# A change to a kernel

A Trainium2 kernel in raw Bass. Each change is traced through the code before it is run; then its result is given, and at the end why.

## The inputs

From the reference program:

~~~python
D_MODEL = 1024
BATCH = 1
SEQ = 512
DEPTH = 1
CHUNK = 64
N_META = 16
Q_BLOCK = 128
EPS = 1e-6
ROPE_THETA = 10000.0
CONV_W = 256
CONV_K = 3
MLA_HEADS = 8
QK_NOPE = 64
QK_ROPE = 32
QK_HEAD = QK_NOPE + QK_ROPE
V_HEAD = 64
MLA_W = MLA_HEADS * V_HEAD
Q_RANK = 256
KV_RANK = 128
RET_HEADS = 4
RET_HEAD = 64
RET_W = RET_HEADS * RET_HEAD
D_MIX = CONV_W + MLA_W + RET_W
IN_SPLITS = (CONV_W, CONV_W, CONV_W, CONV_W, Q_RANK, KV_RANK, QK_ROPE, MLA_W, RET_W, RET_W, RET_W, RET_W)
D_IN = int(np.sum(IN_SPLITS))
IN_OFFSETS = tuple(int(o) for o in np.cumsum(IN_SPLITS)[:-1])
MIX_WIDTH = D_MODEL
ATTN_WIDTH = MIX_WIDTH // 2
CONV_WIDTH = MIX_WIDTH - ATTN_WIDTH
HEAD_DIM = 64
N_HEADS = ATTN_WIDTH // HEAD_DIM
DILATED_PATTERNS = ((128, 1), (512, 4), (2048, 16))
CONV_KERNEL = 31
N_EXPERTS = 16
CAPACITY_FACTOR = 2
D_FF_EXPERT = 2816
NEG_INF = -1e30
IN_COLS = 3 * ATTN_WIDTH + 2 * CONV_WIDTH
_drawn_inputs = setup_inputs
def setup_inputs(seed=0):
    out = dict(first_inputs(seed))
    for name, value in second_inputs(seed + 1).items():
        if name != "x":
            out[name + "_2"] = value
    return out
def setup_inputs(seed=0):
    import zlib
    import numpy as np
    out = dict(_drawn_inputs(seed))
    spreads = {}
    factors = {'conv_b': 5.803,
     'q_a_norm': 8.0,
     'kv_a_norm': 6.714,
     'q_norm': 8.0,
     'k_norm': 8.0,
     'ret_norm': 3.117,
     'norm1_g_2': 4.703,
     'q_norm_g_2': 8.0,
     'k_norm_g_2': 8.0,
     'conv_dw_b_2': 5.858,
     'conv_ln_g_2': 13.539,
     'conv_ln_b_2': 8.0,
     'norm2_g_2': 4.129}
    for name, (base, spread) in spreads.items():
        noise = np.random.default_rng([zlib.crc32(name.encode()), seed]).standard_normal(out[name].shape)
        drawn = base * np.exp(spread * noise) if base else spread * noise
        out[name] = __import__('jax').numpy.asarray(drawn.astype(out[name].dtype))
    for name, factor in factors.items():
        out[name] = (out[name] * factor).astype(out[name].dtype)
    return out
~~~

## The kernel

This version passes the check below. Parts that the changes do not touch are left out, as marked.

~~~python
from contextlib import ExitStack
import numpy as np
import concourse.bass as bass
from concourse import mybir
F32 = mybir.dt.float32
U32 = mybir.dt.uint32
ALU = mybir.AluOpType
ACT = mybir.ActivationFunctionType
AX = mybir.AxisListType
P = 128
D = 1024
KD = D // P
S = 512
NT = S // P
META = 16
LT = S + META
# ... lines 17 to 19 left out
QH, NOPE, ROPE, VH, MH = 96, 64, 32, 64, 8
# ... lines 21 to 24 left out
SH, CG_W = 4, 32
# ... lines 26 to 28 left out
VTAPS = SH * (NQ - NPE) - 1
CW = S + SH * NQ
RW = S + SH * (NQ - 1)
E, CAP, FF = 16, 64, 2816
FH = FF // 2
FJ = FH // P
# ... lines 35 to 44 stand in the diff
PAIRS = SLOTS // 2
PRE = KD // 2 - 1
FIRST_ORDER = [0, 2, 1, 3]
CHUNKS = 24
RH2 = FJ * D
W2_AT = 2 * FF
WS = SLOTS * FF
YT2_AT = WS - KD * S
WSLOT = KD * 544
XOFF = WS + 2 * WSLOT
PRE_AT = XOFF + NT * D
SMALL = PRE_AT + FF
TURNS = [2, 3, 1, 0]
PRM = {}
def _prm_layout():
    at = 0
# ... lines 61 to 70 left out
    at = 0
# ... lines 72 to 85 left out
        self.arena, self.at, self.end = arena, at, end
# ... lines 87 to 91 left out
class Own:
    def __init__(self, eng, sem):
        self.eng, self.sem, self.n = eng, sem, 0
    def __call__(self, ins):
        ins.then_inc(self.sem, 1)
# ... lines 97 to 100 left out
def build(nc, x, meta, wd, w_uq, w_ukv, w_router, w1, w3, w2, prm, ident_d, tab_d, iota_d, mask_d, out):
    with ExitStack() as ctx:
        A = ctx.enter_context(nc.sbuf_tensor("arena", [P, TOTAL], F32))
        PS = ctx.enter_context(nc.psum_tensor("PS", [P, 8, 512], F32))
# ... lines 105 to 107 left out
        X = A[:, XOFF:XOFF + NT * D].rearrange("p (t d) -> p t d", t=NT)
        sm = Carve(A, SMALL, TOTAL)
        ident = sm(P)
        prm_s = sm(NPRM)
        wr = sm(KD * E).rearrange("p (k e) -> p k e", k=KD)
# ... lines 113 to 128 left out
        def prm_c(name, i=0, n=1):
            a, _ = PRM[name]
# ... lines 131 to 166 left out
        KT = c1(MH * LT).rearrange("p (h c) -> p h c", h=MH)
        rq_a, rq_b = (c1(4 * 32).rearrange("p (t c) -> p t c", t=4) for _ in range(2))
        rk_a, rk_b = (c1(5 * 32).rearrange("p (t c) -> p t c", t=5) for _ in range(2))
        RT1, RT2 = c1(512), c1(512)
        SCR = c1(1024)
        SD = [A[:, QK0:QK0 + 1792], BUFA[:, 0:1792], A[:, c1.at - 2048:c1.at - 256], A[:, BUFA_AT + 1792:BUFA_AT + 3584]]
# ... lines 173 to 195 left out
        QT2, KT2 = (c2(4 * S).rearrange("p (j c) -> p j c", j=4) for _ in range(2))
        SM = [A[:, 512 * i:512 * (i + 1)] for i in range(6)]
        PT2 = c2(1024).rearrange("p (f c) -> p f c", f=2)
        tq_a, tq_b, tk_a, tk_b = (c2(4 * 64).rearrange("p (t c) -> p t c", t=4) for _ in range(4))
# ... lines 200 to 203 left out
        RG += [c2(RW) for _ in range(2)]
        DWD = [PT2.rearrange("p f c -> p (f c)"), c2(1024), U2f[:, 0:1024], U2f[:, 1024:2048]]
        LSQ = U2f.rearrange("p (b c) -> p b c", b=4)
        RING = [A[:, i * 2 * FF:(i + 1) * 2 * FF] for i in range(PAIRS)]
        PRE_IN = [A[:, WS:WS + FF], A[:, PRE_AT:PRE_AT + FF]]
        W2R = A[:, W2_AT:W2_AT + 2 * RH2].rearrange("p (h j c) -> p h j c", h=2, j=FJ)
# ... lines 210 to 212 left out
        HHJ = HH.rearrange("p (c j) -> p j c", j=FJ)
        HT = ca(FJ * P).rearrange("p (j c) -> p j c", j=FJ)
# ... lines 215 to 217 left out
        G = cb(S)
        XE = cb(KD * CAP).rearrange("p (k c) -> p k c", k=KD)
        JUNK = A[:, cb_g:cb_g + D]
        YE = cb(512)
# ... lines 222 to 228 left out
        AFF, AEX = (cb(NT * E).rearrange("p (t e) -> p t e", t=NT) for _ in range(2))
# ... lines 230 to 233 left out
        names = """cst_in prm_in tab_in gp_ready ustat u_ready ut_psum ut_ready lat_psum sq_ready lat_ready stat_psum lat_exp
        lat_rstd rv_psum sil_psum sil_done qk_psum qk_evac ms_ready ms_exp q_ready k_ready qT_psum
        kT_psum qT_evac kT_evac e_psum e_free rr_ready rrT_psum rrT_evac sil_exp sil_one sil_sig f_psum cc_evac cx_done cz_done
        conv_y rs_psum ret_s ro_psum ro_sq ro_ms ro_v ro_exp yr_ready rv_evac s_psum nm_ready p_done pt_psum
        pt_evac ptm_evac ps_ready pv_psum yo_free op_psum xo_done
        dwd_ready dtap_done tap_done conv_psum f2_psum b_exp cu_done z_psum z_sq z_ms z_rs z_free zr_ready zT_psum zT_evac v_evac s2_psum nm2_ready
# ... lines 240 to 246 stand in the diff
        rg_in = [sem(f"rg_in{b}") for b in range(4)]
        ring_in = [sem(f"ring_in{i}") for i in range(PAIRS)]
        tail_in = [sem(f"tail_in{i}") for i in range(2)]
        pre_in = [sem(f"pre_in{i}") for i in range(2)]
        half_in = x_in[0:4]
        def place(m, first):
# ... lines 253 to 258 stand in the diff
            ws_level.append(level[g % 2])
        released = {0: ("lat_psum", 4), 1: ("sil_psum", 2), 2: ("e_psum", 5), 3: ("sil_psum", 6), 4: ("f_psum", 4),
                    5: ("f_psum", 8), 6: ("op_psum", 7), 7: ("op_psum", 8), 8: ("f2_psum", 4), 9: ("f2_psum", 8),
                    10: ("z_psum", 4), 11: ("z_psum", 8), 12: ("z_psum", 12)}
        def group(g):
            n = sum(c for _, c in GROUPS[g][1])
# ... lines 265 to 280 left out
        def _(sp):
            def load_group(g):
                if g >= 2:
                    name, v = released[g - 2]
                    sp.wait_ge(s[name], v)
                at = 0
                for c, n in GROUPS[g][1]:
                    sp.dma_start(group(g)[:, :, at:at + n],
                                 wd[GROUPS[g][0]].rearrange("(k p) c -> p k c", p=P)[:, :, c:c + n]).then_inc(ws_in[g % 2], 16)
                    at += n
            sp.dma_start(X[:, 0, :], x[0:P, :]).then_inc(x_in[0], 16)
            sp.dma_start(ident, ident_d).then_inc(s["cst_in"], 16)
            for t in range(1, NT):
                if t == NT - 1:
                    load_group(0)
                sp.dma_start(X[:, t, :], x[t * P:(t + 1) * P, :]).then_inc(x_in[t], 16)
                if t == 1:
                    sp.dma_start(prm_s, prm).then_inc(s["prm_in"], 16)
            sp.dma_start(XM[0:META, :], meta).then_inc(x_in[4], 16)
            sp.dma_start(tab, tab_d).then_inc(s["tab_in"], 16)
            load_group(1)
            sp.dma_start(UPW[:, 0:1536].rearrange("p (k c) -> p k c", k=2), w_uq.rearrange("(k p) c -> p k c", p=P)).then_inc(s["tab_in"], 16)
            sp.dma_start(UPW[:, 1536:2560], w_ukv).then_inc(s["tab_in"], 16)
            sp.dma_start(wr, w_router.rearrange("(k p) e -> p k e", p=P)).then_inc(s["tab_in"], 16)
            sp.dma_start(iota, iota_d).then_inc(s["tab_in"], 16)
            sp.dma_start(QT[QH:QH + NT], mask_d[:, 0:S].unsqueeze(1).to_broadcast([NT, MH, S])).then_inc(s["tab_in"], 16)
            sp.dma_start(KT[QH:QH + NT], mask_d[:, S:S + LT].unsqueeze(1).to_broadcast([NT, MH, LT])).then_inc(s["tab_in"], 16)
            def spread(b):
                sp.wait_ge(s["gp_ready"], 3)
                sp.wait_ge(s["cu_done"], b + 1)
                for i in range(4):
                    for d in range(SH):
                        sp.dma_start(RG[4 * b + i][CG_W * d:CG_W * (d + 1), :],
# ... lines 314 to 321 left out
            sp.wait_ge(s["yt2_evac"], 4)
            sp.wait_ge(s["y2_done"], 4)
            w1v = w1.rearrange("e (p k) f -> e p (k f)", p=P)
            w3v = w3.rearrange("e (p k) f -> e p (k f)", p=P)
            w2v = w2.rearrange("e (h p j) d -> e h p (j d)", h=2, p=P)
            def pair(e, m):
                if m < 4:
                    w, at = w1v[e], m
                elif m < 8:
                    w, at = w3v[e], m - 4
# ... lines 332 to 337 stand in the diff
                    if first and m == PRE:
                        sp.dma_start(PRE_IN[1], pair(0, m)[:, FF:2 * FF]).then_inc(pre_in[1], 16)
                        continue
                    if first and i == PAIRS - 1:
                        sp.wait_ge(s["op2_psum"], 8)
                        sp.dma_start(PRE_IN[0], pair(0, PRE)[:, 0:FF]).then_inc(pre_in[0], 16)
                    if first and i >= PAIRS:
                        read = 2 * [q for q in range(CHUNKS // 2) if q != PRE][i - PAIRS]
                        for f in range(2):
                            sp.wait_ge(s["ring_used"], read + f + 1)
                            sp.dma_start(RING[i % PAIRS][:, f * FF:(f + 1) * FF], pair(0, m)[:, f * FF:(f + 1) * FF]).then_inc(ring_in[i % PAIRS], 16)
# ... lines 349 to 372 stand in the diff
            gp.memset(ones, 1.0)
            gp.memset(eps, EPS)
            gp.memset(stat, 1.0)
            gp.memset(rstd, 1.0)
            gp.memset(var, 1.0)
# ... lines 378 to 390 left out
            gp.tensor_scalar(REP[0:META, :].rearrange("p (h m) -> p h m", h=MH), ident[0:META, 0:META].unsqueeze(1).to_broadcast([META, MH, META]),
# ... lines 392 to 412 left out
            def add_blocks(src, ready):
                for j in range(1, 4):
                    gp.wait_ge(s[ready], j + 1)
                    i = gp.tensor_tensor(LA, src[:, 0, :] if j == 1 else LA, src[:, j, :], ALU.add)
# ... lines 417 to 420 left out
            for b in range(4):
                gp.wait_ge(s["dtap_done"], b + 1)
                for j in range(DVT, VTAPS):
# ... lines 424 to 426 left out
                    i = gp.tensor_tensor(CA[:, b, :], CA[:, b, :], LA, ALU.add)
# ... lines 428 to 436 left out
        def _(act):
            own = Own(act, s["act_own"])
# ... lines 439 to 444 left out
            for t in range(5):
                _, n = toks(t)
                src = X[:, t, :] if t < NT else XM[0:META, :]
# ... lines 448 to 455 left out
            def rv_out(t):
                _, n = toks(t)
                act.wait_ge(s["rv_psum"], t + 1)
                act.activation(KR[0:n, t, :], PS[0:n, t % 2, 0:32], ACT.Copy)
                act.activation(RV[0:n, t * 256:(t + 1) * 256], PS[0:n, t % 2, 32:288], ACT.Copy).then_inc(s["rv_evac"], 1)
# ... lines 461 to 471 left out
            def evac(t):
                _, n = toks(t)
# ... lines 474 to 488 left out
            def head_stats(t):
                _, n = toks(t)
# ... lines 491 to 501 left out
            def rrT_out(t):
# ... lines 503 to 507 left out
                act.activation(RKT[:, :, c:c + n], ps[:, 2:4, 0:n], ACT.Copy).then_inc(s["rrT_evac"], 1)
# ... lines 509 to 532 left out
            def conv_copy(b):
                act.wait_ge(s["f_psum"], 5 + 2 * b)
                act.activation(CU1[:, b, :].rearrange("p (h c) -> p h c", h=2), PS[:, 2:4, 0:LH], ACT.Copy).then_inc(s["cc_evac"], 1)
# ... lines 536 to 555 left out
            def pt_out(n):
# ... lines 557 to 560 left out
                act.activation(PT[n % 2][:, :, 0:c], PS[:, 4:6, 0:c], ACT.Copy).then_inc(s["pt_evac"], 1)
# ... lines 562 to 613 left out
            def v_out(t):
                act.wait_ge(s["z_psum"], 2 * NT + 1 + t)
                act.activation(V2[:, t * 512:(t + 1) * 512], PS[:, 4 + t % 4, :], ACT.Copy).then_inc(s["v_evac"], 1)
# ... lines 617 to 625 left out
            def pt2_out(n):
# ... lines 627 to 629 left out
                act.activation(PT2, PS[:, 4:6, :], ACT.Copy).then_inc(s["pt2_evA"], 1)
            def yt2_out(t):
                act.wait_ge(s["pv2_psum"], 4 * (t + 1))
                act.activation(YT2[:, 0:4, t * P:(t + 1) * P], PS[:, 7 - t % 2, :].rearrange("p (j c) -> p j c", j=4), ACT.Copy)\
# ... lines 634 to 644 left out
            def h2n_out(t):
                act.activation(H2N[:, t, :].rearrange("p (k q) -> p k q", k=KD), X[:, t, :].rearrange("p (q k) -> p k q", k=KD), ACT.Copy, scale=rstd[:, t:t + 1]).then_inc(s["h2n_ready"], 1)
            for t in range(NT):
# ... lines 648 to 651 left out
                own(act.activation(JUNK, X[:, t, :], ACT.Square, accum_out=stat[:, t:t + 1]))
# ... lines 653 to 655 left out
                act.activation(AEX[:, t, :], PS[:, 7, t * E:(t + 1) * E], ACT.Exp, scale=rstd[:, t:t + 1], bias=NMX[:, t:t + 1],
# ... lines 657 to 659 left out
            def gather_copy(e, halves):
                w = 512 // halves
                for a in range(halves):
                    act.wait_ge(s["gx_psum"], 2 * e + (a + 1) * (3 - halves))
                    act.activation(XT[:, a * w:(a + 1) * w], PS[:, 7 - a, 0:w], ACT.Copy).then_inc(s["xt_ready"], 3 - halves)
            def expert(e, first, last_one):
                act.wait_ge(s["ring_used"], e * CHUNKS + KD)
                if not first:
                    act.wait_ge(s["hh_done"], e)
                act.activation(S1, PF[:, 0:FH], ACT.Silu).then_inc(s["s1_done"], 1)
                if not last_one:
                    gather_copy(e + 1, 1)
# ... lines 672 to 680 stand in the diff
                expert(e, False, False)
            expert(E - 1, False, True)
        @block.vector
        def _(dve):
            own = Own(dve, s["dve_own"])
            def refine(y, sums, inv_n, have_v=None, signal=None):
                n, w = y.shape
                v, a = var[0:n, 0:w], newt[0:n, 0:w]
                if have_v is None:
                    own(dve.tensor_scalar(v, sums, inv_n, EPS, ALU.mult, ALU.add))
# ... lines 691 to 694 left out
                i = dve.scalar_tensor_tensor(y, a, 1.5, y, ALU.add, ALU.mult)
# ... lines 696 to 702 left out
            def rows(ap, h):
# ... lines 704 to 706 left out
            for t in range(6):
                if t < 5:
                    _, n = toks(t)
                    dve.wait_ge(s["ustat"], t + 1)
                    refine(rstd[0:n, t:t + 1], stat[0:n, t:t + 1], 1.0 / D)
                    dve.tensor_scalar(DIAG[t % 2][0:n, 0:n], ident[0:n, 0:n], rstd[0:n, t:t + 1], None, ALU.mult).then_inc(s["u_ready"], 1)
# ... lines 713 to 722 left out
            for b in range(4):
# ... lines 724 to 726 left out
                elif b == 2:
# ... lines 728 to 732 left out
            own(dve.tensor_scalar(var[:, 0:4], PS[:, 7, 32:36], 1.0 / 256, EPS, ALU.mult, ALU.add))
            own(dve.tensor_scalar(var[:, 4:8], PS[:, 7, 36:40], 1.0 / 128, EPS, ALU.mult, ALU.add))
            own(dve.tensor_scalar(var[0:META, 8:9], PS[0:META, 7, 40:41], 1.0 / 128, EPS, ALU.mult, ALU.add))
# ... lines 736 to 740 left out
            own(dve.tensor_reduce(krs, KRQ, AX.X, ALU.add))
# ... lines 742 to 746 left out
            own(dve.tensor_tensor(KRG, KRQ, KRT, ALU.add))
            def silu(e, z, dst):
                own(dve.tensor_scalar(e, e, 1.0, None, ALU.add))
# ... lines 750 to 753 left out
            def reduce_heads(t):
                _, n = toks(t)
# ... lines 756 to 763 left out
                dve.tensor_scalar(m[0:n, 8:16], m[0:n, 8:16], krs[0:n, t:t + 1], None, ALU.add).then_inc(s["ms_ready"], 1)
            def apply_heads(t):
                _, n = toks(t)
# ... lines 767 to 771 left out
                if t < NT:
# ... lines 773 to 785 left out
                    dve.tensor_tensor(q[:, :, 64:96], t1, t2, ALU.add).then_inc(s["q_ready"], 1)
                k = KTOK[t % 2][0:n, :].rearrange("p (h c) -> p h c", h=MH)
                own(dve.tensor_tensor(k[:, :, 0:NOPE], k[:, :, 0:NOPE], bc(r[0:n, 8:16], NOPE), ALU.mult))
                dve.tensor_tensor(k[:, :, 64:96], rows(KRG[0:n, t, :], MH), bc(r[0:n, 8:16], ROPE), ALU.mult).then_inc(s["k_ready"], 1)
            def kT_out(t):
                _, n = toks(t)
# ... lines 792 to 797 left out
            def rotate(t):
                _, n = toks(t)
# ... lines 800 to 811 left out
                dve.tensor_tensor(t2[:, :, 32:64], src[:, :, 0:32], rows(rss[0:n, t, 32:64], h), ALU.mult).then_inc(s["e_free"], 1)
                dve.wait_ge(s["e_free"], t + 1)
                own.settle()
                dve.tensor_tensor(t1, t1, t2, ALU.add).then_inc(s["rr_ready"], 1)
            def silu_one(i, e):
                dve.wait_ge(s["sil_exp"], i + 1)
                dve.tensor_scalar(e, e, 1.0e18, 1.0, ALU.min, ALU.add).then_inc(s["sil_one"], 1)
# ... lines 819 to 833 left out
            def ret_decay(i):
                h, b = 2 * (i // 10) + i % 2, i // 2 % 5
                dve.wait_ge(s["rs_psum"], i + 1)
                if b < NT:
                    n = S - b * P
                    o = [0, 512, 896, 1152][b]
                    ins = dve.tensor_tensor(SD[h][:, o:o + n], PS[:, i % 2, 0:n], dec[:, h, 0:n], ALU.mult)
                else:
                    ins = dve.tensor_tensor(SD[h][0:META, 1280:1792], PS[0:META, i % 2, :], dec[0:META, h, META:LT], ALU.mult)
                ins.then_inc(s["ret_s"], 1)
# ... lines 844 to 854 left out
            def ret_var(j):
                dve.wait_ge(s["ro_ms"], j + 1)
                dve.tensor_scalar(RVAR[j], PS[:, j, :], EPS, None, ALU.add).then_inc(s["ro_v"], 1)
# ... lines 858 to 904 left out
            def row_max(i):
# ... lines 906 to 910 left out
                dve.tensor_reduce(nmax[:, i % 4:i % 4 + 1], PF[:, b * 512:b * 512 + n], AX.X, ALU.max, negate=True).then_inc(s["nm_ready"], 1)
# ... lines 912 to 951 left out
            def residual(q):
                t, n = TURNS[q // 2], q % 2
                dve.wait_ge(s["op_psum"], q + 1)
                xs = X[:, t, n * 512:(n + 1) * 512]
                dve.tensor_tensor(xs, xs, PS[:, out_bank(q), :], ALU.add).then_inc(s["xo_done"], 1)
            def norm_row(k):
# ... lines 958 to 960 left out
                dve.tensor_scalar(U2[k % 2], X[:, t, :], rstd[:, t:t + 1], None, ALU.mult).then_inc(s["u_ready"], 1)
# ... lines 962 to 996 left out
            def ln_affine(j):
# ... lines 998 to 1001 left out
                dve.tensor_scalar(CA[:, j, :], CA[:, j, :], prm_c("lng", j), prm_c("lnb", j), ALU.mult, ALU.add).then_inc(s["ly_ready"], 1)
            def ln_one(j):
                dve.wait_ge(s["sil_exp"], 9 + j)
                dve.tensor_scalar(SCB[j % 2], SCB[j % 2], 1.0e18, 1.0, ALU.min, ALU.add).then_inc(s["sil_one"], 1)
# ... lines 1006 to 1009 left out
            for i in range(2 * NT):
# ... lines 1011 to 1015 left out
                dve.tensor_reduce(ms[i % 2][:, 0:8], XSQ.rearrange("p (h c) -> p h c", h=H2), AX.X, ALU.add).then_inc(s["z_ms"], 1)
# ... lines 1017 to 1031 left out
                dve.tensor_tensor(t1, t1, t2, ALU.add).then_inc(s["zr_ready"], 1)
                if i == 0:
                    taps(3)
                if i < 4:
                    dve.wait_ge(s["tap_done"], i + 1)
                    dve.wait_ge(s["conv_psum"], i + 1)
                    dve.tensor_tensor(CA[:, i, :], CA[:, i, :], PS[:, 2 + i % 2, :], ALU.add).then_inc(s["cv_done"], 1)
# ... lines 1039 to 1043 left out
                if i == 6:
                    dve.wait_ge(s["var_psum"], 1)
                    dve.tensor_scalar(LV, PS[:, 3, :], EPS, None, ALU.add).then_inc(s["lv_ready"], 1)
# ... lines 1047 to 1058 left out
            def row_max2(i):
# ... lines 1060 to 1065 left out
                dve.tensor_tensor_reduce(out=SM[i % 6], in0=PS[:, 2 * (i // 2 % 2) + i % 2, :], in1=cm[:, S - P - t * P:2 * S - P - t * P], scale=-1.0,
                                         scalar=3.0e38, op0=ALU.add, op1=ALU.min, accum_out=nmax[:, i % 4:i % 4 + 1]).then_inc(s["nm2_ready"], 1)
            def norm_p2(n):
# ... lines 1069 to 1072 left out
                for f in range(2):
                    p = SM[(2 * n + f) % 6]
                    ins = dve.tensor_scalar(p, p, li[:, f:f + 1], None, ALU.mult)
                ins.then_inc(s["ps2_ready"], 1)
# ... lines 1077 to 1081 left out
            def residual2(i):
                t, n = i // 2, i % 2
                dve.wait_ge(s["op2_psum"], i + 1)
                xs = X[:, t, n * 512:(n + 1) * 512]
                dve.tensor_tensor(xs, xs, PS[:, (i - 1) % 4 if i else 7, :], ALU.add).then_inc(s["xo2_done"], 1)
# ... lines 1087 to 1117 left out
            def count_last_tile(e, bank, value):
                m = (NT - 1) * P
                count(NT - 1, 0, bank, 0, m, ALU.is_ge, value, YE)
                for t in range(NT - 1):
                    count(t, 3, bank, m, S, ALU.is_gt, value, XT[:, t * P:])
                count(NT - 1, 1, bank, m, S, ALU.is_gt, value, YE[:, m:])
                count_equal(NT - 1, bank, value, XT[:, m:]).then_inc(s["cnt_done"], 1)
                dve.wait_ge(s["cnt_done"], e + 1)
                dve.tensor_reduce(RANK, CNT, AX.X, ALU.add).then_inc(s["rank_done"], 1)
# ... lines 1127 to 1129 left out
            for t in range(NT):
# ... lines 1131 to 1144 left out
                if t == NT - 1:
                    dve.wait_ge(s["abT_psum"], NT - 1)
                    dve.wait_ge(s["aff_ready"], NT - 1)
                    count_early(0, 6, AFF[:, :, 0:1], YE), own(count_early(1, 6, AFF[:, :, 0:1], XT))
                    own.settle()
                    own(count_early(2, 6, AFF[:, :, 0:1], YE))
# ... lines 1151 to 1160 left out
            def rank(e):
# ... lines 1162 to 1165 left out
                for t in range(NT - 1):
                    count_early(t, 7, AUXE[:, :, 1:2], [H2TF[:, 0:S], H2TF[:, S:D], G][t])
                count_last_tile(e, 7, AUXE[:, :, 1:2])
            def gather_out(e, halves):
                n = 4 // halves
                for a in range(halves):
                    dve.wait_ge(s["xT_psum"], 2 * e + (a + 1) * (3 - halves))
                    dve.tensor_tensor(XE.rearrange("p (f j) c -> p j f c", f=2)[:, a * n:(a + 1) * n],
                                      PS[:, 7 - a, 0:n * P].rearrange("p (j f c) -> p j f c", j=n, f=2),
                                      prm_c("n2x", 0, 8).rearrange("p (f j) -> p j f", f=2)[:, a * n:(a + 1) * n].unsqueeze(3).to_broadcast([P, n, 2, CAP]),
                                      ALU.mult).then_inc(s["xe_ready"], 3 - halves)
            def slots_out(e):
                dve.wait_ge(s["idg_psum"], e + 1)
                dve.tensor_copy(IDG, PS[:, 7, 0:2]).then_inc(s["idg_ready"], 1)
            def expert(e, last_one):
                if not last_one:
                    rank(e + 1)
                dve.wait_ge(s["s1_done"], e + 1)
                dve.wait_ge(s["ring_used"], e * CHUNKS + 2 * KD)
                dve.tensor_tensor(HH, S1, PF[:, 3 * 512:3 * 512 + FH], ALU.mult).then_inc(s["hh_done"], 1)
                dve.wait_ge(s["idg_ready"], e + 1)
# ... lines 1187 to 1205 stand in the diff
                expert(e, False)
            expert(E - 1, True)
        @block.tensor
        def _(pe):
            def project(dst, lhs, rhs, inc=None, v=None):
                for k in range(KD):
# ... lines 1212 to 1216 left out
            for _ in range(7):
                pe.matmul(PS[:, 7, 0:256], X[:, 0, 0:P], X[:, 0, 0:256], start=True, stop=True)
            w = group(0)
            def turn_in(t):
                _, n = toks(t)
                src = X[:, t, :] if t < NT else XM[0:META, :]
# ... lines 1223 to 1272 left out
            def turn_q(t):
                pe.wait_ge(s["q_ready"], t + 1)
                pe.wait_ge(s["rrT_evac"], t) if t >= 1 else pe.wait_ge(s["rv_evac"], 5)
                for h in range(MH):
                    i = pe.transpose(PS[0:QH, h // 4, (h % 4) * P:(h % 4 + 1) * P], QTOK[t % 2][:, h * QH:(h + 1) * QH], ident)
# ... lines 1278 to 1352 left out
            def scores(i):
# ... lines 1354 to 1359 left out
                ins = pe.matmul(PS[:, b, 0:m], q, KT[0:QH + NT, h, 0:m], start=True, stop=True)
                if n > m:
                    ins = pe.matmul(PS[:, b + 1, 0:n - m], q, KT[0:QH + NT, h, m:n], start=True, stop=True)
                ins.then_inc(s["s_psum"], 1)
# ... lines 1364 to 1509 left out
            def turn_z(i):
# ... lines 1511 to 1515 left out
                for j in range(4):
                    ins = pe.transpose(PS[:, i % 2, j * P:(j + 1) * P], XT1[:, j * P:(j + 1) * P], ident)
                ins.then_inc(s["zT_psum"], 1)
            def conv(b):
# ... lines 1520 to 1525 left out
                for q in range(NPE):
                    for i in range(4):
                        n = q * 4 + i
                        ins = pe.matmul(PS[CG_W * i:CG_W * (i + 1), 2 + b % 2, :], DWD[b][:, n * CG_W:(n + 1) * CG_W],
                                        RG[4 * b + i][:, SH * q:SH * q + S], start=q == 0, stop=q == NPE - 1, skip_group_check=True)
                ins.then_inc(s["conv_psum"], 1)
# ... lines 1532 to 1561 left out
            def turn_p2(n):
# ... lines 1563 to 1565 left out
                for f in range(2):
                    for b in range(NT):
                        ins = pe.transpose(PS[:, 4 + f, b * P:(b + 1) * P], SM[(2 * n + f) % 6][:, b * P:(b + 1) * P], ident)
                ins.then_inc(s["pt2_psum"], 1)
            def values2(n):
# ... lines 1571 to 1574 left out
                for b in range(NT):
                    for f in range(2):
                        h = 2 * j + f
                        ins = pe.matmul(PS[64 * f:64 * f + 64, 7 - t % 2, j * P:(j + 1) * P], V2[:, b * 512 + h * HD:b * 512 + (h + 1) * HD],
                                        PT2[:, f, b * P:(b + 1) * P], start=b == 0, stop=b == NT - 1, skip_group_check=True)
                ins.then_inc(s["pv2_psum"], 1)
            pe.wait_ge(s["v_evac"], NT - 1)
            def out_project2(i, k0, k1):
# ... lines 1583 to 1590 left out
                for k in range(k0, k1):
                    ins = pe.matmul(PS[:, (i - 1) % 4 if i else 7, :], YT2[:, k, t * P:(t + 1) * P], wg[:, k, :], start=k == 0, stop=k == KD - 1)
                if k1 == KD:
                    ins.then_inc(s["op2_psum"], 1)
# ... lines 1595 to 1617 left out
            def logits(t, f):
                pe.wait_ge(s["h2T_ready"], 2 * t + f + 1)
                for k in range(4 * f, 4 * f + 4):
                    i = pe.matmul(PS[:, 7, t * E:(t + 1) * E], H2T[:, k, :], wr[:, k, :], start=k == 0, stop=k == KD - 1, skip_group_check=True)
                if f == 1:
                    i.then_inc(s["lg_psum"], 1)
            def turn_own(t, bank):
                return pe.transpose(PS[:, bank, t * P:(t + 1) * P], AB[:, t, :], ident)
# ... lines 1626 to 1643 left out
            def keep_busy(n):
                for _ in range(n):
                    pe.matmul(PS[:, 3, 0:256], ident, X[:, 0, 0:256], start=True, stop=True)
# ... lines 1647 to 1653 left out
            def gather(e, halves):
                w = 512 // halves
                for a in range(halves):
                    for t in range(NT):
                        pe.wait_ge(s["sel_ready"], e * NT + t + 1)
                        for f in range(2):
                            i = pe.matmul(PS[64 * f:64 * f + 64, 7 - a, 0:w], SEL[:, t, :], H2N[:, t, f * 512 + a * w:f * 512 + (a + 1) * w],
                                          start=t == 0, stop=t == NT - 1, skip_group_check=True)
                    i.then_inc(s["gx_psum"], 3 - halves)
            def slots(e):
                pe.wait_ge(s["aux_ready"], e + 1)
                pe.wait_ge(s["xe_ready"], 2 * e + 2)
                for t in range(NT):
                    for f in range(2):
                        i = pe.matmul(PS[64 * f:64 * f + 64, 7, 0:2], SEL[:, t, :], AUXE[:, t, :],
                                      start=t == 0, stop=t == NT - 1, skip_group_check=True)
                i.then_inc(s["idg_psum"], 1)
            def gather_turn(e, halves):
                for a in range(halves):
                    pe.wait_ge(s["xt_ready"], 2 * e + (a + 1) * (3 - halves))
                    for j in range(4 // halves):
                        at = a * 4 // halves + j
                        i = pe.transpose(PS[:, 7 - a, j * P:(j + 1) * P], XT[:, at * P:(at + 1) * P], ident)
                    i.then_inc(s["xT_psum"], 3 - halves)
            def up13(e, third, first, last_one):
                bank = 3 if third else 0
                for c in range(KD):
# ... lines 1681 to 1684 left out
                    i = place(n // 2, first)
                    slot = RING[i % PAIRS][:, (n % 2) * FF:(n % 2 + 1) * FF]
                    if first and n // 2 == PRE:
                        slot = PRE_IN[n % 2]
                        pe.wait_ge(pre_in[n % 2], 16)
                    elif last_one and n % 2 and n // 2 in LAST_HALVES:
                        pe.wait_ge(half_in[LAST_HALVES.index(n // 2)], 32)
                    elif n % 2 == 0:
                        pe.wait_ge(ring_in[i % PAIRS], landed(i, 2 * e + i // PAIRS + 1, first))
                    for c0, w in FCH:
                        for f in range(2):
# ... lines 1696 to 1701 stand in the diff
                    pe.wait_ge(s["ht_evD"], e)
                    pe.wait_ge(s["ht_evA"], e)
                up13(e, False, first, last_one)
                if first:
                    slots(0)
                else:
                    pe.wait_ge(s["sc_add"], e * (2 * NT))
                if not last_one:
                    if first:
                        pe.wait_ge(s["idg_ready"], 1)
                    pe.wait_ge(s["ab_ready"], NT + 1 + e)
                    for t in range(NT):
                        i = turn_own(t, 7)
                    i.then_inc(s["abT_psum"], 1)
# ... lines 1716 to 1735 stand in the diff
                            at = 2 * j + d
# ... lines 1737 to 1763 stand in the diff
            expert(0, True, False)
            with pe.Fori(1, E - 1) as e:
                expert(e, False, False)
            expert(E - 1, False, True)
def _tables():
    f = np.float32
# ... lines 1770 to 1781 left out
    for names, dim, pos in ((("mcc", "mss"), ROPE, pos1), (("rcc", "rss"), RD, pos1), (("bcc", "bss"), HD, pos2)):
        for name, v in zip(names, ropes(dim, pos)):
# ... lines 1784 to 1806 left out
        at, n = PRM[name]
# ... lines 1808 to 1853 left out
~~~

## The check

Each version is built for the chip and then run in the instruction-level simulator with its race detector on. The run must end, and the outputs must be finite and agree with the reference within bounds. A version can fail by a data race, a semaphore race, a deadlock, NaN or inf, wrong values, a read of memory that it has not written, or a refusal by the build. The simulator fills memory that was never written with NaN and refuses most reads of bytes that still belong to an earlier tile. The race detector takes semaphore waits and drains, with what follows from them, as order. Queue order serves between TensorE's matmuls and transposes, except in the row-tile case below; on another engine it does not order a compute instruction's write after an earlier compute instruction's read, whatever the distance. It also counts as data races, when nothing orders them, two engines on one PSUM bank and 32-partition quadrant, reads included; two matmuls from different row tiles of one tiling mode into one bank and quadrant; and two Pool instructions in which different Q7 cores both read or both write the same 16 partitions, the cores being counted from each operand's start partition. A wait on an engine's compute instruction covers its earlier compute instructions. Most reads of SBUF or PSUM bytes last written under another tensor's name are refused, padding included.

## Change 1, to the kernel above

~~~diff
--- before.py
+++ after.py
@@ -35,10 +35,10 @@
 FCH = [(0, 512), (512, 512), (1024, 384)]
 CHUNK_TO = [5, 10, 16, 21]
 LAST_HALVES = [6, 7, 9, 10]
-LAST_CUT = [(11, 0, 2560), (16, 2560, 4608), (20, 4608, 5632)]
-LAST_BANK = [0, 7, 1, 2, 3, 4, 5, 6]
-LAST_ACT = [1, 4]
-LAST_DVE = [0, 2, 3, 5, 6, 7]
+LAST_ROWS = {8: [11], 9: [6, 11], 10: [6, 11], 11: [5, 9, 11]}
+LAST_ACT = [1, 3]
+LAST_DVE = [0, 2]
+LC = 256
 SCRATCH = 2048
 TOTAL = 53200 + (16384 - SCRATCH) // 4
 SLOTS = 12
@@ -240,7 +240,7 @@
         p2_done pt2_psum pt2_evA pv2_psum ps2_ready yt2_evac cv_done ln_sum mean_psum cen_done lsq_done
         var_psum lv_ready lrs_done ly_ready y2_done op2_psum xo2_done h2n_ready h2T_psum h2T_ready lg_psum
         lg_sub lg_exp aff_ready ab_ready abT_psum cnt_done rank_done gates_ready sel_ready aux_ready gx_psum idg_psum idg_ready xt_ready xT_psum xe_ready s1_done hh_done
-        ring_used ht_psum ht_evD ht_evA ye_ready sc_psum sc_add sc_copy out_done act_own dve_own gp_own""".split()
+        ring_used ht_psum ht_evD ht_evA ye_ready sc_psum sc_add tail_psum tail_add tail_copy out_done act_own dve_own gp_own""".split()
         s = {n: sem(n) for n in names}
         x_in = [sem(f"x_in{i}") for i in range(5)]
         ws_in = [sem(f"ws_in{i}") for i in range(2)]
@@ -253,6 +253,9 @@
             return m if first and m < PRE else m - 1
         def landed(i, v, first):
             return v * 16 if i % PAIRS == PAIRS - 1 or first and i < PAIRS else v * 16 + 16
+        def last_filled(m):
+            more = tail_in if m == 11 else [half_in[LAST_HALVES.index(m)]] if m in LAST_HALVES else []
+            return [ring_in[place(m, False) % PAIRS]] + more
         ws_level, level = [], [0, 0]
         for g, (_, parts) in enumerate(GROUPS):
             level[g % 2] += 16 * len(parts)
@@ -332,6 +335,9 @@
                 else:
                     w, at = w2v[e, (m - 8) // 2], m % 2
                 return w[:, at * 2 * FF:(at + 1) * 2 * FF]
+            def last_rows(m, j0, j1):
+                rows = w2[E - 1].rearrange("(h p j) d -> h p j d", h=2, p=P)[m % 2]
+                return rows[:, j0:j1, (m - 8) // 2 * 512:(m - 8) // 2 * 512 + 512]
             def expert_loads(e, first, last_one=False):
                 for m in range(CHUNKS // 2):
                     i = place(m, first)
@@ -349,24 +355,28 @@
                         continue
                     if not first:
                         sp.wait_ge(s["ring_used"], e * CHUNKS + 2 * m - SLOTS + 2)
+                    if last_one and m >= 8:
+                        for j0, j1, filled in zip([0] + LAST_ROWS[m], LAST_ROWS[m], last_filled(m)):
+                            sp.dma_start(RING[i % PAIRS][:, j0 * 512:j1 * 512].rearrange("p (j c) -> p j c", c=512),
+                                         last_rows(m, j0, j1)).then_inc(filled, 16)
+                        continue
                     if last_one and m in LAST_HALVES:
                         for f, filled in enumerate([ring_in[i % PAIRS], half_in[LAST_HALVES.index(m)]]):
                             sp.dma_start(RING[i % PAIRS][:, f * FF:(f + 1) * FF], pair(e, m)[:, f * FF:(f + 1) * FF]).then_inc(filled, 16)
-                        continue
-                    if last_one and m == CHUNKS // 2 - 1:
-                        for (_, a, b), filled in zip(LAST_CUT, [ring_in[i % PAIRS]] + tail_in):
-                            sp.dma_start(RING[i % PAIRS][:, a:b], pair(e, m)[:, a:b]).then_inc(filled, 16)
                         continue
                     sp.dma_start(RING[i % PAIRS], pair(e, FIRST_ORDER[m] if first and m < 4 else m)).then_inc(ring_in[i % PAIRS], 16)
             expert_loads(0, True)
             with sp.Fori(1, E - 1) as e:
                 expert_loads(e, False)
             expert_loads(E - 1, False, True)
-            for t in range(NT):
-                sp.wait_ge(s["sc_copy"], sum(n < 2 * t + 2 for n in LAST_ACT))
-                sp.wait_ge(s["sc_add"], (E - 1) * 2 * NT + sum(n < 2 * t + 2 for n in LAST_DVE))
-                sp.dma_start(out[t * P:(t + 1) * P, :], X[:, t, :]).then_inc(s["out_done"], 16)
-            sp.wait_ge(s["out_done"], 16 * NT)
+            for d in range(2):
+                for t in range(NT):
+                    if t in LAST_ACT:
+                        sp.wait_ge(s["tail_copy"], 2 * d + LAST_ACT.index(t) + 1)
+                    else:
+                        sp.wait_ge(s["tail_add"], 2 * d + LAST_DVE.index(t) + 1)
+                    sp.dma_start(out[t * P:(t + 1) * P, d * 512:(d + 1) * 512], X[:, t, d * 512:(d + 1) * 512]).then_inc(s["out_done"], 16)
+            sp.wait_ge(s["out_done"], 16 * 2 * NT)
         @block.gpsimd
         def _(gp):
             own = Own(gp, s["gp_own"])
@@ -672,9 +682,10 @@
                 act.wait_ge(s["ht_psum"], e + 1)
                 act.activation(HT[:, 0:4, :], PF[:, 0:4 * P].rearrange("p (j c) -> p j c", j=4), ACT.Copy).then_inc(s["ht_evA"], 1)
                 if last_one:
-                    for n in LAST_ACT:
-                        act.wait_ge(s["sc_psum"], e * (2 * NT) + n + 1)
-                        act.activation(X[:, n // 2, n % 2 * 512:n % 2 * 512 + 512], PS[:, LAST_BANK[n], :], ACT.Copy).then_inc(s["sc_copy"], 1)
+                    for d in range(2):
+                        for t in LAST_ACT:
+                            act.wait_ge(s["tail_psum"], NT * d + t + 1)
+                            act.activation(X[:, t, d * 512:(d + 1) * 512], PS[:, t, :], ACT.Copy).then_inc(s["tail_copy"], 1)
             gather_copy(0, 2)
             expert(0, True, False)
             with act.Fori(1, E - 1) as e:
@@ -1187,19 +1198,25 @@
                 dve.tensor_scalar(G, iota_row, IDG[:, 0:1], IDG[:, 1:2], ALU.is_equal, ALU.mult).then_inc(s["gates_ready"], 1)
                 dve.wait_ge(s["ht_psum"], e + 1)
                 dve.tensor_copy(HT[:, 4:FJ, :], PF[:, 4 * P:FH].rearrange("p (j c) -> p j c", c=P)).then_inc(s["ht_evD"], 1)
-                if not last_one:
-                    gather_out(e + 1, 1)
+                if last_one:
+                    for d in range(2):
+                        dve.wait_ge(s["ring_used"], e * CHUNKS + 2 * KD + d + 1)
+                        dve.tensor_copy(YE[:, d * LC:(d + 1) * LC], PS[:, 6 + d, 0:LC]).then_inc(s["ye_ready"], 1)
+                        for t in LAST_DVE:
+                            dve.wait_ge(s["tail_psum"], NT * d + t + 1)
+                            xs = X[:, t, d * 512:(d + 1) * 512]
+                            dve.tensor_tensor(xs, xs, PS[:, t, :], ALU.add).then_inc(s["tail_add"], 1)
+                    return
+                gather_out(e + 1, 1)
                 dve.wait_ge(s["ring_used"], (e + 1) * CHUNKS)
                 dve.tensor_copy(YE, PS[:, 6, :]).then_inc(s["ye_ready"], 1)
-                if not last_one:
-                    dve.wait_ge(s["gates_ready"], e + 1)
-                    slots_out(e + 1)
-                for n in LAST_DVE if last_one else range(2 * NT):
+                dve.wait_ge(s["gates_ready"], e + 1)
+                slots_out(e + 1)
+                for n in range(2 * NT):
                     t, d = n // 2, n % 2
                     dve.wait_ge(s["sc_psum"], e * (2 * NT) + n + 1)
                     xs = X[:, t, d * 512:(d + 1) * 512]
-                    b = LAST_BANK[n] if last_one else [3, 4, 5, 7][n % 4]
-                    dve.tensor_tensor(xs, xs, PS[:, b, :], ALU.add).then_inc(s["sc_add"], 1)
+                    dve.tensor_tensor(xs, xs, PS[:, [3, 4, 5, 7][n % 4], :], ALU.add).then_inc(s["sc_add"], 1)
             gather_out(0, 2)
             slots_out(0)
             with dve.Fori(0, E - 1) as e:
@@ -1696,6 +1713,44 @@
                             i = pe.matmul(PS[64 * f:64 * f + 64, bank + c0 // 512, 0:w], XE[:, k, :], slot[:, f * FH + c0:f * FH + c0 + w],
                                           start=n % KD == 0, stop=n % KD == KD - 1, skip_group_check=True)
                     i.then_inc(s["ring_used"], 1)
+            def last_down(e):
+                def preload(d):
+                    for t in LAST_ACT:
+                        pe.matmul(PS[:, t, :], ident, X[:, t, d * 512:(d + 1) * 512], start=True, stop=False, skip_group_check=True)
+                def products(m, d):
+                    i = place(m, False)
+                    slot = RING[i % PAIRS]
+                    for j in range(FJ):
+                        if j == 0:
+                            pe.wait_ge(ring_in[i % PAIRS], landed(i, 2 * e + 2, False))
+                        elif j in LAST_ROWS[m]:
+                            n = LAST_ROWS[m].index(j)
+                            pe.wait_ge(last_filled(m)[n + 1], 16 if m == 11 else 32)
+                        for c in range(2):
+                            ins = pe.matmul(PS[64 * c:64 * c + 64, 6 + d, 0:LC], HT[:, j, 64 * (m % 2):64 * (m % 2) + 64],
+                                            slot[:, j * 512 + c * LC:j * 512 + (c + 1) * LC],
+                                            start=m % 2 == 0 and j == 0, stop=m % 2 == 1 and j == FJ - 1, skip_group_check=True)
+                    if m % 2:
+                        ins.then_inc(s["ring_used"], 1)
+                def scatter(d):
+                    pe.wait_ge(s["ye_ready"], e + 1 + d)
+                    pe.wait_ge(s["gates_ready"], e + 1)
+                    for n in range(2 * NT):
+                        t = n % NT
+                        c = (n + n // NT) % 2
+                        ins = pe.matmul(PS[:, t, c * LC:(c + 1) * LC], G[64 * c:64 * c + 64, t * P:(t + 1) * P],
+                                        YE[64 * c:64 * c + 64, d * LC:(d + 1) * LC], start=t in LAST_DVE, stop=True, skip_group_check=True)
+                        if n >= NT:
+                            ins.then_inc(s["tail_psum"], 1)
+                preload(0)
+                products(8, 0), products(9, 0)
+                products(10, 1)
+                scatter(0)
+                pe.wait_ge(s["tail_copy"], 2)
+                preload(1)
+                products(11, 1)
+                pe.wait_ge(s["tail_add"], 2)
+                scatter(1)
             def expert(e, first, last_one):
                 pe.wait_ge(s["xe_ready"], 1 if first else 2 * e + 2)
                 if not first:
@@ -1716,20 +1771,17 @@
                 up13(e, True, first, last_one)
                 if not last_one:
                     gather(e + 1, 1)
-                def preload(n):
-                    pe.matmul(PS[:, LAST_BANK[n], :], ident, X[:, n // 2, n % 2 * 512:n % 2 * 512 + 512], start=True, stop=False, skip_group_check=True)
-                if last_one:
-                    preload(LAST_ACT[0])
                 pe.wait_ge(s["hh_done"], e + 1)
                 for j in range(FJ):
                     i = pe.transpose(PF[:, j * P:(j + 1) * P], HHJ[:, j, :], ident)
                 i.then_inc(s["ht_psum"], 1)
                 if not last_one:
                     gather_turn(e + 1, 1)
-                if last_one:
-                    preload(LAST_ACT[1])
                 pe.wait_ge(s["ht_evA"], e + 1)
                 pe.wait_ge(s["ht_evD"], e + 1)
+                if last_one:
+                    last_down(e)
+                    return
                 for f in range(2):
                     for j in range(FJ):
                         for d in range(2):
@@ -1737,27 +1789,20 @@
                             if at in (0, FJ):
                                 i = place(KD + 2 * f + at // FJ, False)
                                 pe.wait_ge(ring_in[i % PAIRS], landed(i, 2 * e + 2, False))
-                            if last_one and at % FJ == FF // 512 and KD + 2 * f + at // FJ in LAST_HALVES:
-                                pe.wait_ge(half_in[LAST_HALVES.index(KD + 2 * f + at // FJ)], 32)
-                            if last_one and f == 1 and at in (LAST_CUT[1][0], LAST_CUT[2][0]):
-                                pe.wait_ge(tail_in[0 if at == LAST_CUT[1][0] else 1], 16)
                             ins = pe.matmul(PS[64 * d:64 * d + 64, 6, :], HT[:, j, 64 * f:64 * f + 64], W2R[:, f, j, d * 512:(d + 1) * 512],
                                             start=f == 0 and j == 0, stop=f == 1 and j == FJ - 1, skip_group_check=True)
                             if at in CHUNK_TO:
                                 ins.then_inc(s["ring_used"], 1)
-                if not last_one:
-                    slots(e + 1)
+                slots(e + 1)
                 pe.wait_ge(s["ye_ready"], e + 1)
                 pe.wait_ge(s["gates_ready"], e + 1)
-                if not last_one:
-                    pe.wait_ge(s["idg_ready"], e + 2)
+                pe.wait_ge(s["idg_ready"], e + 2)
                 for n in range(2 * NT):
                     t, d = n // 2, n % 2
-                    if n >= 4 and not last_one:
+                    if n >= 4:
                         pe.wait_ge(s["sc_add"], e * (2 * NT) + n - 3)
-                    b, fresh = (LAST_BANK[n], n in LAST_DVE) if last_one else ([3, 4, 5, 7][n % 4], True)
-                    pe.matmul(PS[:, b, :], G[64 * d:64 * d + 64, t * P:(t + 1) * P], YE[64 * d:64 * d + 64, :],
-                              start=fresh, stop=True, skip_group_check=last_one).then_inc(s["sc_psum"], 1)
+                    pe.matmul(PS[:, [3, 4, 5, 7][n % 4], :], G[64 * d:64 * d + 64, t * P:(t + 1) * P], YE[64 * d:64 * d + 64, :],
+                              start=True, stop=True).then_inc(s["sc_psum"], 1)
             pe.wait_ge(s["h2n_ready"], NT)
             gather(0, 2)
             gather_turn(0, 2)
~~~

### Trace

1. Hunks in order.
- Constants: `LAST_CUT` and `LAST_BANK` go; `LAST_ROWS`, tile-based `LAST_ACT`/`LAST_DVE` and `LC = 256` come.
- Names: `sc_copy` goes; `tail_psum`, `tail_add`, `tail_copy` come.
- `last_filled(m)` names each last w2 pair's semaphores.
- `last_rows` and the SP branch load w2 of expert 15 by column half into RING slots 1 to 4.
- Stores: eight half-row DMAs, `out_done` to 128.
- ACT: copies banks 1, 3 to X per d.
- DVE: two YE halves from banks 6, 7; adds from banks 0, 2.
- PE: `last_down` with `preload`, `products`, `scatter`; the general path loses its last-expert cases.

2. Do the loads land where the products read? `place(m, False)` is m-1, so m=8..11 give i=7..10 and slots 1..4. A slot holds 2*FF = 5632 floats, and 11*512 = 5632. `last_rows` takes h = m % 2 and columns (m-8)//2*512, so m=8,9 are h0,h1 of d=0 and m=10,11 are h0,h1 of d=1. `products` uses `HT[:, j, 64 * (m % 2):...]` with `slot[:, j * 512 + c * LC:...]`, so bank 6+d, partitions 64c, receives output columns d*512+c*256. The pairing agrees.

3. Can a load overwrite a live slot? SP waits `e * CHUNKS + 2 * m - SLOTS + 2`. For m=8 that is 360+6, after chunks 4 and 5 of m=2, which used slot 1. For m=11 it is 360+12, after m=5 on slot 4. Closed by that wait.

4. Do the load counts agree? Slot 1 collects 16+32 in expert 0, 14*32 in experts 1 to 14, then 16 for m=2 and 16 for m=8, totalling 528. `landed(7, 32, False)` is 32*16+16 = 528. Slots 2 to 4 count alike. For m=9, rows 6 to 10 raise `half_in[2]`, which the X load already brought to 16, and j=6 waits for 32. For m=10 it is `half_in[3]`. For m=11, j=5 waits on `tail_in[0]` and j=9 on `tail_in[1]`, both for 16. The entry 11 never equals a j. Pairs 6 and 7 keep their own halved loads and the waits in `up13`.

5. `ring_used` rises by 16 in the two `up13` calls and now by only two more, after m=9 and m=11. DVE asks for `e * CHUNKS + 2 * KD + d + 1`, which is 377 and 378: exactly those. The printed SP waits in the last expert stop at 360+12, so the missing six increments strand nobody.

6. Are banks 1, 3, 6 and 7 free? `preload(0)` writes banks 1 and 3 after `hh_done` (HH reads banks 3 to 5) and after both HT copies (banks 0 to 2). The X tiles it reads are settled by `pe.wait_ge(s["sc_add"], e * (2 * NT))`, 120. Bank 6 was copied to YE before expert 14's adds, which that wait covers. Bank 7's last scatter in expert 14 was read by those adds too. In `products` the two c outputs are column tiles on different partition halves with all 128 rows of K, so the start flags do not clear each other.

7. YE: expert 14's PE reads finished before its last `sc_add`. In the last expert d=0 writes columns 0:256 and d=1 writes 256:512, so PE reading the first half never meets DVE writing the second. `ye_ready` goes to 16 and then 17; `scatter` waits 16+d. G is waited at `gates_ready` 16 and no later rank reuses it.

8. `scatter(0)` by hand, with `t = n % NT` and `c = (n + n // NT) % 2`:
- n=0: bank 0, c=0, columns 0:256.
- n=1: bank 1, c=1. n=2: bank 2, c=0. n=3: bank 3, c=1.
- n=4: bank 0, c=1, columns 256:512.
- n=5: bank 1, c=0. n=6: bank 2, c=1. n=7: bank 3, c=0.

Columns, values and start flags are right: the second start in banks 0 and 2 clears status bits but not data, and banks 1 and 3 accumulate on the preloaded X. Each bank is filled once for c=0 and once for c=1.

9. What row tile does each use? The operands are `G[64 * c:64 * c + 64, ...]` and `YE[64 * c:64 * c + 64, ...]`, with K=64 starting at partition 0 or 64. The Trainium skill's TensorE page says the row part of a tile position comes from where the operands start in SBUF, so c=0 and c=1 are two row tiles of the same 64-row mode. Both write all 128 partitions of `PS[:, t, ...]`, hence one bank and all four quadrants. Disjoint columns are no defence: the PSUM page says different row tiles may not access one bank at the same time, that software must order them, and that such a pair raises a collision error.

10. Does anything order n=0 before n=4? The waits on `ye_ready` and `gates_ready` both precede the loop. Inside it are only matmuls and an increment `if n >= NT`, with no PE wait. Between them stand three matmuls, alternating row tiles in other banks. That is distance in the queue, and the check does not accept queue order across row tiles. The skill measures MATMULs completing in program order, yet its PSUM page still demands synchronisation here, and the check names this pair as a race. The suspicion holds for n=0/4, 1/5, 2/6 and 3/7, and again in `scatter(1)`.

11. Was the old code exposed alike? No. Its last scatter gave every n its own bank through `LAST_BANK`, and the looped scatter waits on `sc_add` before reusing a bank. A preload beneath one row tile is a full-array matmul, another tiling mode; the old code had that as well.

12. The remaining handoffs. `tail_psum` counts 1 to 4 for t=0..3, then 5 to 8, matching `NT * d + t + 1`. `preload(1)` waits `tail_copy` 2 before rewriting banks 1 and 3; `scatter(1)` waits `tail_add` 2 before rewriting 0 and 2. Stores wait 2d+index+1 on the right semaphore. Every increment is reached, so no cycle appears, and 8*16 = 128 closes `out_done`.

13. Weighing: the arithmetic, load counts and cross-engine handoffs hold, so neither wrong values nor a hang is expected first. The one fault is the pair of row tiles sharing a bank with no wait between them in `scatter`, present on every schedule and first met at n=4 of `scatter(0)`. The forecast is a data race there.

Verdict before the run: it fails with a data race (chance of passing: 9 in 100).

### Result

The version failed with a data race.

~~~text
PsumBankConflict: PSUM bank conflict (core 0): PE WRITE(PS) and the earlier PE WRITE(PS) both use PSUM bank 0, partitions 0-31, and nothing orders them: the earlier instruction is PE instruction #4467 and engine PE is only synchronized with PE instructions through #4444. PSUM collision: two Tensor Engine matmuls from different row tiles (stationary operands at SBUF partitions 0 and 64, tiling mode 64x128) write the same PSUM bank quadrant (partitions 0-127 and 0-127) without ordering. The PE array runs different row tiles of one tiling mode concurrently; on trn2 this is NRT error 1004 (PSUM_COLLISION) at 4 or more fp32 columns per matmul and silently wrong sums at 1-2 columns.
Prior Instruction I-5258 :  PE Matmult wait:S[gates_ready]>=16 out=[dt.float32@PS_set:[[4096, 128], [1, 256]]] in=[dt.float32@arena_set+52319:[[56784, 64], [1, 256]], dt.float32@arena_set+51295:[[56784, 64], [1, 128]]] start_tensor_calc=True stop_tensor_calc=True tile_size=(64, 128) tile_position=(0, 0) 
Current Instruction I-5262 :  PE Matmult out=[dt.float32@PS_set+256:[[4096, 128], [1, 256]]] in=[dt.float32@arena_set+3686495:[[56784, 64], [1, 256]], dt.float32@arena_set+3685471:[[56784, 64], [1, 128]]] start_tensor_calc=True stop_tensor_calc=True tile_size=(64, 128) tile_position=(64, 0)  update:S[tail_psum]++1
~~~

## Trying a fix

Step 10 found this fault. Prior I-5258 is n=0 at `tile_position=(0, 0)`, PE #4467; current I-5262 is n=4 at (64, 0), `PS_set+256`, bank 0. PE is synchronized only through #4444. The repair needs a PE completion wait between the halves of `scatter`.

~~~diff
--- before.py
+++ after.py
@@ -1741,4 +1741,7 @@
                         ins = pe.matmul(PS[:, t, c * LC:(c + 1) * LC], G[64 * c:64 * c + 64, t * P:(t + 1) * P],
                                         YE[64 * c:64 * c + 64, d * LC:(d + 1) * LC], start=t in LAST_DVE, stop=True, skip_group_check=True)
+                        if n == NT - 1:
+                            ins.then_inc(s["sc_psum"], 1)
+                            pe.wait_ge(s["sc_psum"], e * (2 * NT) + d + 1)
                         if n >= NT:
                             ins.then_inc(s["tail_psum"], 1)
~~~

`sc_psum` stands at 120 after expert 14 and has no other printed use in the last expert. The n=3 matmul raises it to 121 for d=0 and 122 for d=1, and a wait on it covers n=0 to 2, so all four banks change row tile in order. DVE's older `sc_psum` waits precede `sc_add` 120, which PE has awaited. The remaining risk is a second fault that the first hid, in the loads or the handoffs of `last_down`. Chance of passing: 86 in 100.

The patched version passed the check.

The pass confirms that ordering the first four scatter matmuls before the last four closes the race, and that no second fault stopped this check; the patched version was not run on a chip. The patch cures the fault in both scatters and gives up any overlap of the two groups of four. "The repair needs a PE completion wait" is too narrow: giving each bank a single row tile, by changing how `YE` is filled and read, would mend it too.

## Why change 1 failed

The rule is in the message and in the Trainium skill's PSUM page: different row tiles may not write one bank at the same time, and software must order them. Before the change `LAST_BANK` gave each matmul of the last scatter its own bank.

A chip is at risk as well: the message and the skill give error 1004 at four or more fp32 columns, and these have 256, though three matmuls stand between the pair and no chip run is shown.

The trace in hindsight. Steps 9 and 10 decided it, and both hold.

Recounted: 528 for slot 1, `ring_used` 377 and 378, `tail_psum` 4 and 8, `out_done` 128; they agree.

The 16 that step 4 takes for `half_in` comes from the printed X loads. The first result stopped at bank 0, so it settled neither the other three pairs, `scatter(1)`, nor the later handoffs of step 12. The patched version passed with all of them in place: its one wait orders the four pairs in each scatter, and the check found no fault in the later handoffs.

To carry over. When matmuls from different row tiles of one tiling mode, such as two K=64 matmuls whose operands start at SBUF partitions 0 and 64, write the same PSUM bank and 32-partition quadrant, check for a wait between them; disjoint columns and intervening matmuls do not order different row tiles.
